# A change to a kernel

A Trainium2 kernel in raw Bass for eight cores. Each change is traced through the code before it is run; then its result is given, and at the end why.

## The inputs

From the reference program:

~~~python
D_MODEL = 1024
BATCH = 2
SEQ = 8192
DEPTH = 1
HEAD_DIM = 64
GRID_W = 64
NA_HEADS = 8
NA_KH_MAX = 8
NA_KW = 16
NA_QCB = NA_KW
NA_SPAN = 2 * NA_KW
SW_HEADS = 8
SW_KV_HEADS = 2
SW_WINDOW = 128
SW_BLOCK = 128
T5_BUCKETS = 32
T5_MAX_DIST = 128
FFN_HIDDEN = -(-8 * D_MODEL // (3 * 256)) * 256
A_W = NA_HEADS * HEAD_DIM
B_QW = SW_HEADS * HEAD_DIM
B_KVW = SW_KV_HEADS * HEAD_DIM
IN_WIDTHS = [A_W, A_W, A_W, B_QW, B_KVW, B_KVW, D_MODEL, D_MODEL]
IN_WIDTH = sum(IN_WIDTHS)
IN_SPLITS = list(np.cumsum(IN_WIDTHS)[:-1])
RMS_EPS = 1e-6
NEG_INF = -1e30
def setup_inputs(seed: int = 0) -> dict:
    key = jax.random.key(seed)
    ks = jax.random.split(key, 18)
    f32 = jnp.float32
    def w(k, shape, fan_in):
        return jax.random.normal(k, shape, f32) * fan_in ** -0.5
    def gain(k, shape):
        return 1.0 + 0.05 * jax.random.normal(k, shape, f32)
    return {
        "x": jax.random.normal(ks[0], (BATCH, SEQ, D_MODEL), f32),
        "norm_mix": gain(ks[1], (DEPTH, D_MODEL)),
        "w_in": w(ks[2], (DEPTH, D_MODEL, IN_WIDTH), D_MODEL),
        "q_norm_a": gain(ks[3], (DEPTH, HEAD_DIM)),
        "k_norm_a": gain(ks[4], (DEPTH, HEAD_DIM)),
        "rpb_a": 0.1 * jax.random.normal(ks[5], (DEPTH, 2 * NA_KH_MAX - 1, 2 * NA_KW - 1, NA_HEADS), f32),
        "q_norm_b": gain(ks[6], (DEPTH, HEAD_DIM)),
        "k_norm_b": gain(ks[7], (DEPTH, HEAD_DIM)),
        "sink_b": 1.0 + 0.5 * jax.random.normal(ks[8], (DEPTH, SW_HEADS), f32),
        "t5_table": 0.1 * jax.random.normal(ks[9], (T5_BUCKETS, SW_HEADS), f32),
        "w_branch_a": w(ks[10], (DEPTH, A_W, D_MODEL), A_W),
        "w_branch_b": w(ks[11], (DEPTH, B_QW, D_MODEL), B_QW),
        "w_out": w(ks[12], (DEPTH, D_MODEL, D_MODEL), D_MODEL),
        "norm_ffn": gain(ks[13], (DEPTH, D_MODEL)),
        "w_gate": w(ks[14], (DEPTH, D_MODEL, FFN_HIDDEN), D_MODEL),
        "w_up": w(ks[15], (DEPTH, D_MODEL, FFN_HIDDEN), D_MODEL),
        "w_down": w(ks[16], (DEPTH, FFN_HIDDEN, D_MODEL), FFN_HIDDEN),
    }
~~~

## The kernel

This version passes the check below. Parts that the changes do not touch are left out, as marked.

~~~python
import numpy as np
import concourse.bass as bass
import concourse.mybir as mybir
from concourse.bass_utils import run_bass_kernel_spmd
F32 = mybir.dt.float32
BF16 = mybir.dt.bfloat16
AF = mybir.ActivationFunctionType
ALU = mybir.AluOpType
AX = mybir.AxisListType
NCORES = 8
D = 1024
T = 8192
TOK = 2048
NT = 16
NE = 20
# ... lines 16 to 20 left out
MYBASE = 17920
SB_TOP = 229376
TOTAL = SB_TOP - MYBASE
_TILE_ORDER = np.arange(128).reshape(2, 8, 8).transpose(1, 0, 2).reshape(128)
def _t5_bucket(rel):
    half = 16
# ... lines 27 to 33 left out
def _build_tabA(rpb, s):
# ... lines 35 to 40 left out
    for v, cb in enumerate([0, 1, 3]):
# ... lines 42 to 45 left out
        dc = np.clip(kc[:, None] - qc[None, :], -15, 15) + 15
        for i in range(5):
# ... lines 48 to 50 left out
            if (i == 3 and s == 0) or (i == 4 and s == 3):
                ok = np.ones((128, 64), dtype=bool)
            vals = rpb[np.clip(dr + 7, 0, 14), dc, :]
            vals = np.where((ok & colok)[:, :, None], vals, np.float32(NEG))
            for hh in range(2):
                out[:, v, hh, :, i, :] = np.transpose(vals[:, :, order[hh]], (0, 2, 1))
    return np.ascontiguousarray(out.reshape(128, 6 * HS))
def _build_tabB(t5):
    out = np.full((3, 128, 8, 128), NEG, dtype=np.float32)
    k = _TILE_ORDER[:, None]
    q = _TILE_ORDER[None, :]
    for jb in range(3):
        rel = (jb - 1) * 128 + k - q
        ok = np.abs(rel) <= 128
        vals = t5[_t5_bucket(rel), :]
        vals = np.where(ok[:, :, None], vals, np.float32(NEG))
        out[jb] = np.transpose(vals, (0, 2, 1))
    return np.ascontiguousarray(np.transpose(out, (1, 0, 2, 3)).reshape(128, 3 * 1024))
def build_program():
    nc = bass.Bass("TRN2", target_bir_lowering=False)
    PE, DVE, ACT, POOL, SP = nc.tensor, nc.vector, nc.scalar, nc.gpsimd, nc.sync
    def din(name, shape, dt=F32):
        return nc.dram_tensor(name, list(shape), dt, kind="ExternalInput").ap()
    xe = din("xe", [NE * 128, D])
    w_grp = {"vA": din("w_va", [128, 4096]), "kA": din("w_ka", [128, 4096]), "qA": din("w_qa", [128, 4096]),
# ... lines 76 to 87 stand in the diff
    w_y = din("w_y", [8, 128, 1024])
    w_out = din("w_out", [128, 8192])
    w_gu = din("w_gu", [NFC, 128, 2048])
    w_dn = din("w_dn", [NFC, 128, 1024])
# ... lines 92 to 94 left out
    def at(name, shape, dt, rel):
        nbytes = int(np.prod(shape[1:])) * (4 if dt == F32 else 2)
        assert rel % 32 == 0, (name, rel)
        assert rel + nbytes <= TOTAL, (name, rel, nbytes, TOTAL)
        return nc.alloc_sbuf_tensor_at(name, list(shape), dt, offset=MYBASE + rel)
# ... lines 100 to 103 left out
    VB = at("VB", [128, 18, 2, 65], BF16, 70144)
    tabBsb = at("tabBsb", [128, 3, 1024], BF16, 74848)
    ZA = 80992
# ... lines 107 to 129 stand in the diff
    grow = at("grow", [1, D], F32, Z1 + 20480)
# ... lines 131 to 137 stand in the diff
    ZS = ZQ + 16384
    sq = [at("sq%d" % i, [128, 16, 65], F32, ZS + 4160 * i) for i in range(2)]
    qn = [at("qn%d" % i, [128, 1024], BF16, ZS + 8320 + 2048 * i) for i in range(3)]
    TAIL = ZS + 16384
    ssq = [at("ssq%d" % i, [128, 16], F32, TAIL + 64 * i) for i in range(3)]
    rstd = [at("rstd%d" % i, [128, 16], F32, TAIL + 192 + 64 * i) for i in range(3)]
    identf = at("identf", [128, 128], F32, TAIL + 384)
    assert TAIL + 384 + 512 <= CB
    VA = [at("VA%d" % i, [128, 10, 520], BF16, Z1 + 10400 * i) for i in range(2)]
    PT = [at("PT%d" % i, [128, 4, 320], BF16, Z1 + 20800 + 2560 * i) for i in range(6)]
    PR = [at("PR%d" % i, [128, 768], BF16, Z1 + 36160 + 1536 * i) for i in range(3)]
    ot = [at("ot%d" % i, [128, 256], BF16, Z1 + 40768 + 512 * i) for i in range(2)]
    ZG = Z1 + 42080
    wgr = [at("wgr%d" % i, [128, 8, 128], BF16, ZG + 2048 * i) for i in range(4)]
    assert ZG + 8192 + 4096 <= ZQ
# ... lines 153 to 167 left out
    assert ZF + 12288 + 2048 <= ZG
# ... lines 169 to 179 left out
    sgb = [at("sgb%d" % i, [128, 512], F32, x) for i, x in enumerate([ZB + 16384, ZS + 10240])]
    x2t = [at("x2t%d" % i, [128, D], F32, ZX + 4096 * i) for i in range(2)]
    d_at = [ZF + 12288, ZQ + 8192] + [ZO + 2048 * i for i in range(8)] + [ZX + 8192 + 2048 * i for i in range(4)]
    d_at += [ZB + 2048 * i for i in range(6)] + [CB, CB + 2048]
    WD = [at("WD%d" % j, [128, D], BF16, d_at[j]) for j in range(NFC)]
    ps = nc.alloc_psum_tensor("ps", [128, 4096], F32)
    def bank(k, n=1):
        return ps[:, 512 * k:512 * (k + n)]
    def bankbf(k, n=1):
        return ps[:, 512 * k:512 * (k + n)].bitcast(BF16)
    def sem(name):
# ... lines 191 to 204 stand in the diff
    s_va = [sem("va%d" % i) for i in range(2)]
    s_sA, s_expA, s_mulA, s_pvA = sem("sA"), sem("expA"), sem("mulA"), sem("pvA")
    s_recA, s_nA, s_otA, s_oA = sem("recA"), sem("nA"), sem("otA"), sem("oA")
    s_wg = [sem("wg%d" % i) for i in range(4)]
    s_gmm, s_tanh, s_sig = sem("gmm"), sem("tanh"), sem("sig")
    s_gst = [sem("gst%d" % i) for i in range(3)]
    s_sB, s_expB, s_mulB, s_pvB = sem("sB"), sem("expB"), sem("mulB"), sem("pvB")
    s_denB, s_recB, s_nB, s_otB, s_oB = sem("denB"), sem("recB"), sem("nB"), sem("otB"), sem("oB")
    s_wy = [sem("wy%d" % i) for i in range(8)]
    s_wout = sem("wout")
    s_gl = [sem("gl%d" % i) for i in range(6)]
    s_xl2 = [sem("xl2_%d" % i) for i in range(4)]
    s_st2 = [sem("st2_%d" % i) for i in range(4)]
    s_ya, s_yb, s_t1, s_t2, s_yadd = sem("ya"), sem("yb"), sem("t1"), sem("t2"), sem("yadd")
    s_xmm, s_res, s_sq2, s_var2, s_rs2 = sem("xmm"), sem("res"), sem("sq2"), sem("var2"), sem("rs2")
    s_h2, s_h2tr, s_h2T = sem("h2"), sem("h2tr"), sem("h2T")
    s_wgu = [sem("wgu%d" % j) for j in range(11)]
    s_wd = [sem("wd%d" % j) for j in range(6)]
    s_gu, s_silu, s_u, s_dmm, s_fin = sem("gu"), sem("silu"), sem("u"), sem("dmm"), sem("fin")
    s_x2l = [sem("x2l%d" % i) for i in range(2)]
    s_ost = [sem("ost%d" % i) for i in range(2)]
    SPAN = [0, 8, 24, 32]
    CBS = (0, 3, 1, 2)
    VAR = [0, 1, 1, 2]
# ... lines 229 to 235 stand in the diff
        return hTh, (e if e < 2 else e - 16) * 128
# ... lines 237 to 245 stand in the diff
        return 10 * (j // 4) + 3 + 2 * (j % 4)
# ... lines 247 to 255 stand in the diff
        STEPS += [("X", x // 2, x % 2), ("Y", (10 + x) // 8, (10 + x) % 8)]
    STEPS += [("X", x // 2, x % 2) for x in range(22, 32)]
    H2_AT = {STEPS.index(("X", t, 1)) + 2: t for t in range(NT)}
    TR_AT = {STEPS.index(("X", t, 1)) + 4: t for t in range(NT)}
    def pe_program():
        def x_turn(e):
            if e == 0:
                PE.wait_ge(s_ident, 1)
            PE.wait_ge(s_hs, e + 1)
            if e > 0:
                PE.wait_ge(s_hT, e)
            pT = bankbf(0)
            for c in range(8):
                ins = PE.transpose(out=pT[:, c * 128:(c + 1) * 128], in_=hb[e % 4][:, c * 128:(c + 1) * 128],
                                   identity=ident[:])
            ins.then_inc(s_xtr, 1)
# ... lines 272 to 291 stand in the diff
                if e == 1:
                    PE.wait_ge(s_w["kvB"], 16)
                ins = project(e, "kvB", bank(bk + 1)[:, 0:256])
            ins.then_inc(s_proj, 1)
# ... lines 296 to 305 stand in the diff
            ins.then_inc(s_ttr, 1)
        def q_group(tt):
# ... lines 308 to 320 stand in the diff
            if tt == 0:
                PE.wait_ge(s_w["qB"], 32)
            project(tt + 2, "qB", bank(bk + 1)).then_inc(s_proj, 1)
        def scores_A(n):
            hh, cb, kt = unitsA[n]
            q0, q1 = quads(kt)
# ... lines 327 to 334 stand in the diff
            if n < 10:
                PE.wait_ge(s_turn, NE + 2 * q1 + 2)
            for pl in range(2):
                p = 2 * hh + pl
                for par in range(2):
                    hp = 64 * par
                    k0 = kt * 256 + 4 * SPAN[cb]
                    ins = PE.matmul(bank(b0 + par)[:, pl * nq:(pl + 1) * nq],
# ... lines 343 to 346 left out
        def values_A(j):
            n = pv_unit(j)
# ... lines 349 to 355 stand in the diff
            if j % 8 == 0:
                PE.wait_ge(s_va[(j // 8) % 2], 16 * (j // 16 + 1))
            for a, k in enumerate([2 * m + 1, 2 * m + 2, 2 * m, 2 * m + 3]):
# ... lines 359 to 362 left out
                for h in range(4):
                    hd = 4 * hh + 2 * (h % 2) + h // 2
                    ins = PE.matmul(bank(bk)[:, 65 * (hd % 4):65 * (hd % 4) + 65],
                                    lhsT=PT[un % 6][:, h, c0:c0 + 128],
# ... lines 367 to 375 left out
            ins.then_inc(s_otA, 1)
        def gate(g):
# ... lines 378 to 387 stand in the diff
                ins = PE.matmul(bank(gate_bank(g)), lhsT=wgr[q % 4][:, c, :], rhs=hT[:, c, u * 512:(u + 1) * 512],
                                start=(c == 0), stop=(c == 7))
            ins.then_inc(s_gmm, 1)
        def scores_B(n):
# ... lines 392 to 397 left out
            for g in range(2):
                ins = PE.matmul(bank(b0 + g), lhsT=KBT[g * 64:(g + 1) * 64, (t + j) * 128:(t + j + 1) * 128],
                                rhs=QBT[g * 64:(g + 1) * 64, t], start=True, stop=True)
            ins.then_inc(s_sB, 1)
        def values_B(t):
            if t == 0:
                PE.wait_ge(s_oA, 32)
                PE.wait_ge(s_vb, 18)
                PE.wait_ge(s_vone2, 1)
            else:
                PE.wait_ge(s_oB, t)
            for j in range(3):
                n = 3 * t + j
                PE.wait_ge(s_mulB, n + 1)
                for h in range(8):
                    g = h // 4
                    ins = PE.matmul(bank(4 + g)[:, 65 * (h % 4):65 * (h % 4) + 65],
# ... lines 415 to 423 left out
        def branch(u, c):
# ... lines 425 to 433 left out
            for p in range(4):
                ins = PE.matmul(bank(k % 2), lhsT=WY[c][:, p, :], rhs=QAT[:, 4 * u:4 * u + 4, p, :],
# ... lines 436 to 445 left out
        def output(t, half):
# ... lines 447 to 451 left out
            x = 2 * t + half
            if x < 2:
                PE.wait_ge(s_tanh, 63 + x)
            else:
                PE.wait_ge(s_res, x - 1)
            for k in range(8):
                ins = PE.matmul(bank(6 + x % 2), lhsT=yT[u % 2][:, k, i * 128:(i + 1) * 128],
                                rhs=Wout[:, k, half * 512:(half + 1) * 512], start=(k == 0), stop=(k == 7))
# ... lines 460 to 472 left out
        PE.wait_ge(s_gv, 16)
        for half in range(2):
            ins = PE.matmul(bank(1 + half), lhsT=onesrow[:], rhs=grow[:, half * 512:(half + 1) * 512],
                            start=True, stop=True)
        ins.then_inc(s_gbc, 1)
        x_turn(0)
        for e in range(LEAD):
# ... lines 480 to 489 stand in the diff
        for tt in range(NT):
            q_group(tt)
            turn(NE - 2 + tt)
        gate(0)
        gate(1)
        turn(NE + 14)
        gate(2)
        turn(NE + 15)
# ... lines 498 to 529 left out
        for u in range(4):
            for j in range(NFC):
# ... lines 532 to 544 left out
                for c in range(8):
                    PE.matmul(bank(2 * s), lhsT=WGU[j][:, 0, c, :], rhs=hT[:, c, u * 512:(u + 1) * 512],
                              start=(c == 0), stop=(c == 7))
                for c in range(8):
                    ins = PE.matmul(bank(2 * s + 1), lhsT=WGU[j][:, 1, c, :], rhs=hT[:, c, u * 512:(u + 1) * 512],
                                    start=(c == 0), stop=(c == 7))
                ins.then_inc(s_gu, 1)
            for i in range(4):
# ... lines 553 to 556 left out
                elif tile == 1:
# ... lines 558 to 560 left out
                for c in range(2):
                    for j in range(NFC):
# ... lines 563 to 566 left out
                        ins = PE.matmul(bank(d0 + c), lhsT=uT[j][:, i * 128:(i + 1) * 128],
                                        rhs=WD[j][:, c * 512:(c + 1) * 512], start=(j == 0), stop=(j == NFC - 1))
                ins.then_inc(s_dmm, 1)
# ... lines 570 to 577 stand in the diff
            dst, c0 = hT_of(e)
            DVE.wait_ge(s_xtr, e + 1)
            DVE.tensor_copy(out=dst[:, :, c0:c0 + 128],
                            in_=bankbf(0).rearrange("p (a t) -> p a t", a=8)).then_inc(s_hT, 1)
        def reduce(m):
            nh = width(m) // 64
            DVE.wait_ge(s_sq, m + 1)
            if m >= 3:
                DVE.wait_ge(s_rstd, m - 2)
            DVE.tensor_reduce(out=ssq[m % 3][:, 0:nh], in_=sq[m % 2][:, 0:nh, :], axis=AX.X,
                              op=ALU.add).then_inc(s_red, 1)
        def normalize(m):
            w, nh, s = width(m), width(m) // 64, m % 3
            DVE.wait_ge(s_rstd, m + 1)
            if m >= 3:
                DVE.wait_ge(s_ttr, m - 2)
            DVE.tensor_tensor(
                out=qn[s][:, 0:w].rearrange("p (h d) -> p h d", d=64),
                in0=bank(proj_bank(m), 2)[:, 0:w].rearrange("p (h d) -> p h d", d=64),
                in1=rstd[s][:, 0:nh].unsqueeze(2).to_broadcast([128, nh, 64]), op=ALU.mult).then_inc(s_qn, 1)
        def weigh_A(n):
# ... lines 599 to 602 left out
            if n == 0:
                DVE.wait_ge(s_tab, 7)
# ... lines 605 to 618 left out
        def divide_A(j):
# ... lines 620 to 626 left out
            DVE.tensor_tensor(out=ot[i][:].rearrange("p (h d) -> p h d", d=64), in0=ov[:, :, 0:64],
                              in1=rdenA[i][:].unsqueeze(2).to_broadcast([128, 4, 64]),
                              op=ALU.mult).then_inc(s_nA, 1)
        def weigh_B(n):
            t, j = n // 3, n % 3
            DVE.wait_ge(s_expB, n + 1)
            if n == 0:
                DVE.wait_ge(s_tab, 10)
            if n >= 6:
                DVE.wait_ge(s_pvB, n // 3 - 1)
            DVE.tensor_tensor(out=PTb[n % 6][:], in0=PRb[n % 2][:], in1=tabBsb[:, j, :],
                              op=ALU.mult).then_inc(s_mulB, 1)
        def divide_B(t):
# ... lines 640 to 650 left out
            DVE.tensor_tensor(
                out=otb[t % 2][:].rearrange("p (r g d) -> p g r d", r=4, g=2), in0=ov[:, :, :, 0:64],
                in1=rdenB[:].rearrange("p (b h) -> p b h", b=2).unsqueeze(3).to_broadcast([128, 2, 4, 64]),
                op=ALU.mult).then_inc(s_nB, 1)
        def combine(k):
# ... lines 656 to 662 left out
            DVE.tensor_tensor(out=t1s[k % 2][:], in0=bank(k % 2), in1=gl[k % 6][:, 0:512],
                              op=ALU.mult).then_inc(s_t1, 1)
            DVE.wait_ge(s_yb, k + 1)
            DVE.tensor_tensor(out=t2s[k % 2][:], in0=bank(2 + k % 2), in1=gl[k % 6][:, 512:1024],
                              op=ALU.mult).then_inc(s_t2, 1)
        def residual(t, half):
            DVE.wait_ge(s_xmm, 2 * t + half + 1)
            if half == 0:
                DVE.wait_ge(s_xl2[t % 4], 16 * (t // 4 + 1))
            v = xt2[t % 4][:, half * 512:(half + 1) * 512]
            DVE.tensor_tensor(out=v, in0=bank(6 + half), in1=v, op=ALU.add).then_inc(s_res, 1)
        def h2_scale(t):
            DVE.wait_ge(s_rs2, t + 1)
            if t == 0:
                DVE.wait_ge(s_gv, 32)
            if t >= 2:
                DVE.wait_ge(s_h2tr, t - 1)
            DVE.scalar_tensor_tensor(out=h2b[t % 2][:], in0=xt2[t % 4][:], scalar=rs2[:, t:t + 1], in1=gvec[:],
# ... lines 681 to 717 stand in the diff
                divide_A(j)
        divide_A(31)
# ... lines 720 to 724 left out
        for i, (kind, a, b) in enumerate(STEPS):
# ... lines 726 to 734 left out
        for u in range(4):
            for j in range(NFC):
# ... lines 737 to 740 left out
                DVE.tensor_tensor(out=uT[j][:], in0=bank(2 * s + 1), in1=sgb[s][:], op=ALU.mult).then_inc(s_u, 1)
            for i in range(4):
# ... lines 743 to 745 left out
                DVE.tensor_tensor(out=x2t[tile % 2][:], in0=bank(4 + 2 * (i % 2), 2), in1=x2t[tile % 2][:],
                                  op=ALU.add).then_inc(s_fin, 1)
    def act_program():
        def x_square(e):
            ACT.wait_ge(s_xld[e % 8], 16 * (e // 8 + 1))
            if e >= 4:
                ACT.wait_ge(s_xtr, e - 3)
# ... lines 753 to 763 stand in the diff
            ACT.wait_ge(s_proj, m + 1)
            if m == 0:
                ACT.wait_ge(s_ones, 2)
            if width(m) == 640:
                ACT.activation(out=VB[:, m - 1, :, 0:64],
                               in_=bank(proj_bank(m) + 1)[:, 128:256].rearrange("p (h d) -> p h d", d=64),
                               func=AF.Copy).then_inc(s_vb, 1)
            if m >= 2:
                ACT.wait_ge(s_red, m - 1)
            ACT.activation(out=sq[m % 2][:, 0:nh, 0:64],
                           in_=bank(proj_bank(m), 2)[:, 0:w].rearrange("p (h d) -> p h d", d=64),
                           func=AF.Square).then_inc(s_sq, 1)
        def turned(m):
            pT = bankbf(turn_bank(m))
            ACT.wait_ge(s_ttr, m + 1)
            if m < NE:
                ins = ACT.activation(out=KAv[:, :, m // 2, :, m % 2, :],
                                     in_=pT[:, 0:512].rearrange("p (a b c) -> p a b c", b=8, c=16), func=AF.Copy)
                if width(m) == 640:
                    ins = ACT.activation(out=KBT[:, (m - 1) * 128:m * 128], in_=pT[:, 512:640], func=AF.Copy)
            else:
                tt = m - NE
                if tt == 0:
                    ACT.wait_ge(s_qs, 1)
                for dst, sc, c0 in ((QAT, qsA, 0), (QBT, qsB, 512)):
                    ins = ACT.activation(out=dst[:, tt],
                                         in_=pT[:, c0:c0 + 512].rearrange("p (a t) -> p a t", t=128),
                                         func=AF.Copy, scale=sc[:, 0:1])
            ins.then_inc(s_turn, 1)
        def exp_A(n):
# ... lines 794 to 798 left out
            ACT.activation(out=PR[n % 3][:, 0:4 * nq].rearrange("p (b x) -> p b x", b=2),
                           in_=bank(2 * (n % 2), 2).rearrange("p (b x) -> p b x", b=2)[:, :, 0:2 * nq],
                           func=AF.Exp).then_inc(s_expA, 1)
        def out_A(j):
# ... lines 803 to 805 left out
            ACT.activation(out=QAT[:, 4 * m:4 * m + 4, 2 * hh:2 * hh + 2, 32 * cb:32 * cb + 32].rearrange("p t a x -> p a t x"),
                           in_=bankbf(4 + j % 2)[:, 528:784].rearrange("p (a t x) -> p a t x", a=2, x=32),
                           func=AF.Copy).then_inc(s_oA, 1)
        def gate_tanh(g):
# ... lines 810 to 812 left out
            ACT.activation(out=th[g % 3][:], in_=bank(gate_bank(g)), func=AF.Tanh, scale=0.5).then_inc(s_tanh, 1)
        def exp_B(n):
# ... lines 815 to 818 left out
            ACT.activation(out=PRb[n % 2][:], in_=bank(b0, 2), func=AF.Exp).then_inc(s_expB, 1)
        def out_B(t):
            ACT.wait_ge(s_otB, t + 1)
            ACT.activation(
# ... lines 823 to 825 left out
                func=AF.Copy).then_inc(s_oB, 1)
# ... lines 827 to 834 left out
        def h2_copy(t):
            ACT.wait_ge(s_h2tr, t + 1)
            ACT.activation(out=hT[:, :, t * 128:(t + 1) * 128],
# ... lines 838 to 845 stand in the diff
                v = tabAsb[:, (k - 1) * HS:k * HS]
                ACT.activation(out=v, in_=v, func=AF.Exp).then_inc(s_tab, 1)
            else:
                if k == 7:
# ... lines 850 to 871 stand in the diff
            turned(NE - 2 + tt)
            if 1 <= tt <= 10:
                table_step(tt - 1)
        gate_tanh(0)
        gate_tanh(1)
        turned(NE + 14)
# ... lines 878 to 885 stand in the diff
                out_A(j)
            for g in GATE_AT[n]:
# ... lines 888 to 899 left out
        for i, (kind, a, b) in enumerate(STEPS):
# ... lines 901 to 906 left out
        for u in range(4):
            for j in range(NFC):
# ... lines 909 to 914 left out
                ACT.activation(out=sgb[s][:], in_=bank(2 * s), func=AF.Silu).then_inc(s_silu, 1)
    def pool_program():
        def load_w(k, part=0, parts=1):
            n = 8 // parts
            src = w_grp[k].rearrange("p (c n) -> p c n", c=8)
            POOL.dma_start(out=Wsb[k][:, part * n:(part + 1) * n, :],
                           in_=src[:, part * n:(part + 1) * n, :]).then_inc(s_w[k], 16)
        def x_rstd(e):
            POOL.wait_ge(s_stat, e + 1)
            POOL.tensor_scalar(out=rsx[:, e:e + 1], in0=ssqx[:, e:e + 1], scalar1=1.0 / D, scalar2=EPS,
                               op0=ALU.mult, op1=ALU.add).then_inc(s_var, 1)
            POOL.wait_ge(s_var, e + 1)
# ... lines 927 to 938 stand in the diff
            POOL.wait_ge(s_red, m + 1)
            if m >= 3:
                POOL.wait_ge(s_qn, m - 2)
            POOL.tensor_tensor(out=rstd[s][:, 0:nh], in0=ssq[s][:, 0:nh], in1=mhalf[:, 0:nh],
                               op=ALU.pow).then_inc(s_rstd, 1)
# ... lines 944 to 947 left out
        def gate_sig(g):
# ... lines 949 to 951 left out
            POOL.wait_ge(s_tanh, g + 1)
            if g >= 3:
                POOL.wait_ge(s_gst[g % 3], 16 * (g // 3))
            POOL.tensor_scalar(out=sg[g % 3][:], in0=th[g % 3][:], scalar1=0.5, scalar2=0.5,
                               op0=ALU.mult, op1=ALU.add).then_inc(s_sig, 1)
# ... lines 957 to 966 left out
        def x2_rstd(t):
            POOL.wait_ge(s_sq2, t + 1)
            POOL.tensor_scalar(out=rs2[:, t:t + 1], in0=ssq2[:, t:t + 1], scalar1=1.0 / D, scalar2=EPS,
                               op0=ALU.mult, op1=ALU.add).then_inc(s_var2, 1)
# ... lines 971 to 974 left out
        POOL.memset(identf[:], 0.0).then_inc(s_setp, 1)
        POOL.wait_ge(s_setp, 1)
# ... lines 977 to 1002 stand in the diff
            if e == 12:
# ... lines 1004 to 1011 stand in the diff
            rsqrt(NE + tt)
        for g in range(3):
            gate_sig(g)
        for n in range(NA):
            for g in GATE_AT[n]:
                gate_sig(g)
            if n == 8:
                POOL.wait_ge(s_turn, 36)
# ... lines 1020 to 1025 left out
        POOL.dma_start(out=Wout[:].rearrange("p c n -> p (c n)"), in_=w_out).then_inc(s_wout, 16)
# ... lines 1027 to 1031 left out
        for i, (kind, a, b) in enumerate(STEPS):
            if kind == "Y":
                y_add(8 * a + b)
            elif b == 1:
# ... lines 1036 to 1041 left out
            for u, at_step in enumerate((13, 23, 39)):
# ... lines 1043 to 1060 left out
    def sp_program():
        def x_load(e):
            if e >= 4:
                SP.wait_ge(s_hs, max(e - 5, 1))
            SP.dma_start(out=xt[e % 8][:], in_=xe[e * 128:(e + 1) * 128, :]).then_inc(s_xld[e % 8], 16)
        def v_store(e):
            SP.wait_ge(s_vev, e + 1)
# ... lines 1068 to 1074 stand in the diff
                SP.wait_ge(s_pvA, 8 * (k - 1))
            SP.dma_start(
                out=VA[k % 2][:], in_=vscr.rearrange("k b h c x -> k (b h c) x")[:, c0:c0 + 128].rearrange(
                    "k n x -> n k x")).then_inc(s_va[k % 2], 16)
        def gate_store(g):
            q, u = g // 4, g % 4
            SP.wait_ge(s_sig, g + 1)
            SP.dma_start(out=gts[u, q // 2][:, (q % 2) * 512:(q % 2) * 512 + 512],
                         in_=sg[g % 3][:]).then_inc(s_gst[g % 3], 16)
        def gate_load(k):
            u, c = k // 8, k % 8
            if k >= 6:
                SP.wait_ge(s_t2, k - 5)
            for g in (8 * c + u, 8 * c + 4 + u):
                SP.wait_ge(s_gst[g % 3], 16 * (g // 3 + 1))
            SP.dma_start(out=gl[k % 6][:], in_=gts[u, c]).then_inc(s_gl[k % 6], 16)
        def x2_load(t):
            if t >= 4:
                SP.wait_ge(s_st2[t % 4], 16 * (t // 4))
                SP.wait_ge(s_h2, t - 3)
            SP.dma_start(out=xt2[t % 4][:], in_=xe[(t + 2) * 128:(t + 3) * 128, :]).then_inc(s_xl2[t % 4], 16)
        def x2_store(t):
            SP.wait_ge(s_res, 2 * t + 2)
            SP.dma_start(out=out[t * 128:(t + 1) * 128, :], in_=xt2[t % 4][:]).then_inc(s_st2[t % 4], 16)
        def x2t_load(tile):
            if tile < 2:
                SP.wait_ge(s_st2[tile], 64)
                SP.wait_ge(s_h2, 16)
            else:
                SP.wait_ge(s_ost[tile % 2], 16 * (tile // 2))
# ... lines 1105 to 1131 stand in the diff
            gate_store(g)
        for n in range(NA):
# ... lines 1134 to 1140 left out
        SP.wait_ge(s_hs, NE)
        SP.dma_start(out=gvec[:], in_=gffn.partition_broadcast(128)).then_inc(s_gv, 16)
        SP.wait_ge(s_oA, 32)
# ... lines 1144 to 1150 left out
        for i, (kind, a, b) in enumerate(STEPS):
# ... lines 1152 to 1156 left out
            elif b == 1:
# ... lines 1158 to 1160 left out
        for tile in range(NT):
            SP.wait_ge(s_fin, tile + 1)
            SP.dma_start(out=out[tile * 128:(tile + 1) * 128, :], in_=x2t[tile % 2][:]).then_inc(s_ost[tile % 2], 16)
            if tile + 2 < NT:
                x2t_load(tile + 2)
        SP.wait_ge(s_ost[0], 128)
        SP.wait_ge(s_ost[1], 128)
# ... lines 1168 to 1176 left out
def _host_inputs(x, norm_mix, w_in, q_norm_a, k_norm_a, rpb_a, q_norm_b, k_norm_b, sink_b, t5_table,
                 w_branch_a, w_branch_b, w_out, norm_ffn, w_gate, w_up, w_down):
    f = lambda a: np.ascontiguousarray(np.asarray(a, dtype=np.float32))
    x = f(x)
    wi = f(w_in[0]).reshape(8, 128, 4352)
    def cols(a, b):
        return f(wi[:, :, a:b].transpose(1, 0, 2)).reshape(128, -1)
    qb = wi[:, :, 1536:2048].reshape(8, 128, 2, 4, 64).transpose(1, 0, 3, 2, 4)
    gt = wi[:, :, 2304:4352].reshape(8, 128, 2, 8, 128).transpose(3, 2, 1, 0, 4)
    wba = f(w_branch_a[0]).reshape(4, 128, 8, 128).transpose(2, 1, 0, 3)
    wbb = f(w_branch_b[0]).reshape(2, 4, 64, 8, 128).transpose(3, 0, 2, 1, 4).reshape(8, 128, 4, 128)
    wg = f(w_gate[0]).reshape(8, 128, NFC, 128).transpose(2, 1, 0, 3)
    wu = f(w_up[0]).reshape(8, 128, NFC, 128).transpose(2, 1, 0, 3)
    shared = {
        "w_va": cols(1024, 1536), "w_ka": cols(512, 1024), "w_qa": cols(0, 512),
        "w_qb": f(qb).reshape(128, 4096), "w_kvb": cols(2048, 2304),
        "w_gt": f(gt).reshape(16, 128, 1024),
        "w_y": f(np.stack([wba, wbb], axis=2)).reshape(8, 128, 1024),
        "w_out": f(f(w_out[0]).reshape(8, 128, D).transpose(1, 0, 2)).reshape(128, 8 * D),
# ... lines 1196 to 1204 stand in the diff
    tabAs = [_build_tabA(rpb, s) for s in range(4)]
    in_maps = []
# ... lines 1207 to 1222 stand in the diff
def kernel(**inputs):
    if "nc" not in _CACHE:
# ... lines 1225 to 1228 left out
    outp = np.empty((2, T, D), dtype=np.float32)
    for c in range(NCORES):
        b, s = c // 4, c % 4
        o = np.empty((NT, 128, D), dtype=np.float32)
        o[:, _TILE_ORDER] = res.results[c]["out"].reshape(NT, 128, D)
        outp[b, s * TOK:(s + 1) * TOK] = o.reshape(TOK, D)
    return outp
~~~

## The check

Each version is built for the chip and then run in the instruction-level simulator with its race detector on. The run must end, and the outputs must be finite and agree with the reference within bounds. A version can fail by a data race, a semaphore race, a deadlock, NaN or inf, wrong values, a read of memory that it has not written, or a refusal by the build. The simulator fills memory that was never written with NaN and refuses most reads of bytes that still belong to an earlier tile.

## Change 1, to the kernel above

~~~diff
--- before.py
+++ after.py
@@ -76,12 +76,7 @@
              "qB": din("w_qb", [128, 4096]), "kvB": din("w_kvb", [128, 2048])}
     gmix = din("gmix", [1, D])
     gffn = din("gffn", [1, D])
-    qna = din("qna", [64, 1])
-    kna = din("kna", [64, 1])
-    qnb = din("qnb", [64, 1])
-    knb = din("knb", [64, 1])
-    sink = din("sink", [1, 8])
-    vmask = din("vmask", [128, NE])
+    consts = din("consts", [128, 32])
     tabA = din("tabA", [128, 6 * HS])
     tabB = din("tabB", [128, 3 * 1024])
     w_gt = din("w_gt", [16, 128, 1024])
@@ -107,23 +102,23 @@
     tabAsb = at("tabAsb", [128, 6 * HS], BF16, ZA)
     KAT = at("KAT", [128, 4, NE * 128], BF16, ZA + 15360)
     Z1 = ZA + 35840
-    CB = TOTAL - 5088
+    CB = TOTAL - 5216
     gvec = at("gvec", [128, D], F32, CB)
     ident = at("ident", [128, 128], BF16, CB + 4096)
     SM = CB + 4096 + 256
     qsA = at("qsA", [128, 1], F32, SM)
     qsB = at("qsB", [128, 1], F32, SM + 32)
-    gtmp = at("gtmp", [128, 4], F32, SM + 64)
     sinkexp = at("sinkexp", [128, 8], F32, SM + 96)
     mhalf = at("mhalf", [128, 16], F32, SM + 128)
     ssqx = at("ssqx", [128, NE], F32, SM + 192)
     rsx = at("rsx", [128, NE], F32, SM + 288)
     ssq2 = at("ssq2", [128, NT], F32, SM + 384)
     rs2 = at("rs2", [128, NT], F32, SM + 448)
-    vms = at("vms", [128, NE], F32, SM + 512)
+    cst = at("cst", [128, 32], F32, SM + 704)
+    vms = cst[:, 12:32]
     rdenA = [at("rdenA%d" % i, [128, 4], F32, SM + 608 + 32 * i) for i in range(2)]
     rdenB = at("rdenB", [128, 8], F32, SM + 672)
-    assert SM + 704 <= TOTAL
+    assert SM + 832 <= TOTAL
     Wsb = {"vA": at("WvA", [128, 8, 512], BF16, Z1), "kA": at("WkA", [128, 8, 512], BF16, Z1 + 8192),
            "kvB": at("WkvB", [128, 8, 256], BF16, Z1 + 16384)}
     xt = [at("xt%d" % i, [128, D], F32, 4096 * i) for i in range(8)]
@@ -131,7 +126,9 @@
     onesrow = at("onesrow", [1, 128], F32, Z1 + 24576)
     hTh = at("hTh", [128, 8, 512], BF16, Z1 + 36864)
     hb = [at("hb%d" % i, [128, D], BF16, Z1 + 25600 + 2048 * i) for i in range(4)]
-    vst = [at("vst%d" % i, [128, 8, 65], BF16, Z1 + 51200 + 1056 * i) for i in range(3)]
+    NV = 5
+    vst = [at("vst%d" % i, [128, 8, 65], BF16, Z1 + (51200 + 1056 * i if i < 3 else 33792 + 1056 * (i - 3)))
+           for i in range(NV)]
     ZQ = Z1 + 54368
     Wsb["qA"] = at("WqA", [128, 8, 512], BF16, ZQ)
     Wsb["qB"] = at("WqB", [128, 8, 512], BF16, ZQ + 8192)
@@ -191,14 +188,13 @@
         return nc.alloc_semaphore(name)
     s_setp, s_ident, s_ones = sem("setp"), sem("ident"), sem("ones")
     s_xld = [sem("xld%d" % i) for i in range(8)]
-    s_gv, s_vms, s_small = sem("gv"), sem("vms"), sem("small")
-    s_gbc, s_gvec = sem("gbc"), sem("gvec")
+    s_gv, s_cst, s_gbc = sem("gv"), sem("cst"), sem("gbc")
     s_w = {k: sem("w_" + k) for k in w_grp}
     s_tabA, s_tabB = sem("tabA"), sem("tabB")
     s_stat, s_var, s_rsx, s_hs = sem("stat"), sem("var"), sem("rsx"), sem("hs")
     s_xtr, s_hT = sem("xtr"), sem("hT")
     s_vmm, s_vev, s_vone, s_vone2 = sem("vmm"), sem("vev"), sem("vone"), sem("vone2")
-    s_vst = [sem("vst%d" % i) for i in range(3)]
+    s_vst = [sem("vst%d" % i) for i in range(NV)]
     s_proj, s_vb, s_sq, s_red = sem("proj"), sem("vb"), sem("sq"), sem("red")
     s_rstd, s_qn, s_ttr, s_turn, s_qs = sem("rstd"), sem("qn"), sem("ttr"), sem("turn"), sem("qs")
     s_tab, s_zero = sem("tab"), sem("zero")
@@ -229,7 +225,7 @@
     NA, NB, NGATE = 80, 48, 64
     unitsA = [(hh, cb, kt) for cb in CBS for hh in range(2) for kt in range(10)]
     KAv = KAT[:].rearrange("p a (k b x c) -> p a k b x c", b=8, x=2, c=16)
-    VONES = (0, 1, 2, 3, 4, 18, 19)
+    VONES = (0, 1, 5, 6, 18, 19)
     def hT_of(e):
         if 2 <= e <= 17:
             return hT, (e - 2) * 128
@@ -237,9 +233,9 @@
     def width(m):
         return 1024 if m >= NE else 640 if 1 <= m <= 18 else 512
     def proj_bank(m):
-        return 2 * ((m - NE) % 3) if m >= NE else 1 + 2 * (m % 2)
+        return (3, 1, 6)[(m - NE) % 3] if m >= NE else 0 if m == 19 else 1 + 2 * (m % 2)
     def turn_bank(m):
-        return 6 + (m - NE) % 2 if m >= NE else 6
+        return 5 * ((m - NE) % 2) if m >= NE else 5
     def quads(kt):
         return max(kt - 2, 0), min(kt, 7)
     def pv_unit(j):
@@ -247,9 +243,14 @@
     PV_AT = {n: [j for j in range(32) if pv_unit(j) + 2 == n] for n in range(NA)}
     OT_AT = {n: [j for j in range(32) if pv_unit(j) + 4 == n] for n in range(NA)}
     GATE_AT = {n: range(3 + 29 * n // NA, 3 + 29 * (n + 1) // NA) for n in range(NA)}
-    LEAD = 3
+    LEAD = 5
+    FRONT = {}
+    for e in range(NE):
+        if e % 4 != 3:
+            FRONT[e] = LEAD + len(FRONT)
+    assert len(FRONT) == NE - LEAD and all(e <= FRONT[e] for e in FRONT)
     def gate_bank(g):
-        return 2 + g if g < 3 else 6 + g % 2
+        return 1 + g if g < 2 else 6 + g % 2
     GATE_B = {n: range(33 + 31 * n // NB, 33 + 31 * (n + 1) // NB) for n in range(NB)}
     STEPS = [("Y", 0, c) for c in range(8)] + [("Y", 1, 0), ("Y", 1, 1)]
     for x in range(22):
@@ -272,20 +273,22 @@
         def project(e, group, pb):
             src, c0 = hT_of(e)
             for c in range(8):
+                if e == 0 and group == "vA" and c % 4 == 0:
+                    PE.wait_ge(s_w["vA"], 16 + 4 * c)
                 ins = PE.matmul(pb, lhsT=src[:, c, c0:c0 + 128], rhs=Wsb[group][:, c, :], start=(c == 0), stop=(c == 7))
             return ins
         def v_group(e):
             PE.wait_ge(s_hT, e + 1)
-            if e == 0:
-                PE.wait_ge(s_w["vA"], 16)
             if e >= 2:
                 PE.wait_ge(s_vev, e - 1)
-            project(e, "vA", bank(5 + 2 * (e % 2))).then_inc(s_vmm, 1)
+            project(e, "vA", bank(6 + e % 2)).then_inc(s_vmm, 1)
         def k_group(e):
             bk = proj_bank(e)
             if e == 0:
                 PE.wait_ge(s_w["kA"], 16)
-            if e >= 2:
+            if e == 19:
+                PE.wait_ge(s_hT, NE)
+            elif e >= 2:
                 PE.wait_ge(s_qn, e - 1)
             ins = project(e, "kA", bank(bk))
             if width(e) == 640:
@@ -296,10 +299,10 @@
         def turn(m):
             pT = bankbf(turn_bank(m))
             PE.wait_ge(s_qn, m + 1)
-            if m == NE + 1:
-                PE.wait_ge(s_vev, NE)
-            elif m > 0:
-                PE.wait_ge(s_turn, m if m <= NE else m - 1)
+            if 0 < m < NE:
+                PE.wait_ge(s_turn, m)
+            elif m > NE:
+                PE.wait_ge(s_turn, m - 1)
             for c in range(width(m) // 128):
                 ins = PE.transpose(out=pT[:, c * 128:(c + 1) * 128], in_=qn[m % 3][:, c * 128:(c + 1) * 128],
                                    identity=ident[:])
@@ -308,13 +311,12 @@
             bk = proj_bank(NE + tt)
             if tt == 0:
                 PE.wait_ge(s_hT, NE)
-                PE.wait_ge(s_qn, 19)
+                PE.wait_ge(s_qn, 18)
                 PE.wait_ge(s_w["qA"], 32)
             elif tt == 1:
-                PE.wait_ge(s_qn, 20)
+                PE.wait_ge(s_qn, 19)
             elif tt == 2:
-                PE.wait_ge(s_qn, 20)
-                PE.wait_ge(s_vev, 19)
+                PE.wait_ge(s_vev, NE)
             else:
                 PE.wait_ge(s_qn, NE + tt - 2)
             project(tt + 2, "qA", bank(bk))
@@ -327,8 +329,10 @@
             nq = 64 * (q1 - q0 + 1)
             b0 = 2 * (n % 2)
             if n == 0:
+                PE.wait_ge(s_turn, 35)
+                PE.wait_ge(s_tanh, 1)
+            elif n == 1:
                 PE.wait_ge(s_qn, 36)
-            elif n == 1:
                 PE.wait_ge(s_tanh, 2)
             else:
                 PE.wait_ge(s_expA, n - 1)
@@ -349,7 +353,7 @@
             hh, cb, kt = unitsA[n]
             m, base, bk = j % 4, n - kt, 4 + j % 2
             if j < 2:
-                PE.wait_ge(s_tanh, 3)
+                PE.wait_ge(s_turn, 36)
                 PE.wait_ge(s_zero, 1)
             else:
                 PE.wait_ge(s_oA, j - 1)
@@ -378,10 +382,8 @@
             q, u = g // 4, g % 4
             if u == 0:
                 PE.wait_ge(s_wg[q % 4], 16 * (q // 4 + 1))
-            if g < 3:
-                PE.wait_ge(s_qn, 35 if g == 2 else 34)
-            elif g < 5:
-                PE.wait_ge(s_turn, 36 if g == 3 else 35)
+            if g < 4:
+                PE.wait_ge(s_qn, 35 if g >= 2 else 34)
             else:
                 PE.wait_ge(s_tanh, g - 1)
             for c in range(8):
@@ -480,10 +482,10 @@
             x_turn(e + 1)
             v_group(e)
         for e in range(NE):
-            if e + LEAD + 1 < NE:
-                x_turn(e + LEAD + 1)
-            if e + LEAD < NE:
-                v_group(e + LEAD)
+            if e in FRONT:
+                if FRONT[e] + 1 < NE:
+                    x_turn(FRONT[e] + 1)
+                v_group(FRONT[e])
             if e >= 2:
                 turn(e - 2)
             k_group(e)
@@ -570,8 +572,6 @@
     def dve_program():
         def h_scale(e):
             DVE.wait_ge(s_rsx, e + 1)
-            if e == 0:
-                DVE.wait_ge(s_gvec, 2)
             DVE.scalar_tensor_tensor(out=hb[e % 4][:], in0=xt[e % 8][:], scalar=rsx[:, e:e + 1], in1=gvec[:],
                                      op0=ALU.mult, op1=ALU.mult).then_inc(s_hs, 1)
         def h_copy(e):
@@ -681,37 +681,43 @@
                                      op0=ALU.mult, op1=ALU.mult).then_inc(s_h2, 1)
         DVE.wait_ge(s_setp, 2)
         DVE.tensor_copy(out=ident[:], in_=identf[:]).then_inc(s_ident, 1)
+        DVE.wait_ge(s_gbc, 1)
+        DVE.tensor_copy(out=gvec[:], in_=bank(1, 2))
         h_scale(0)
         for e in range(LEAD + 1):
             h_copy(e)
             h_scale(e + 1)
         for e in range(NE):
-            if e + LEAD + 2 < NE:
-                h_scale(e + LEAD + 2)
-            if e + LEAD + 1 < NE:
-                h_copy(e + LEAD + 1)
+            if e in FRONT:
+                if FRONT[e] + 2 < NE:
+                    h_scale(FRONT[e] + 2)
+                if FRONT[e] + 1 < NE:
+                    h_copy(FRONT[e] + 1)
             if e >= 1:
                 normalize(e - 1)
             reduce(e)
             if e == 1:
-                DVE.wait_ge(s_small, 144)
-                DVE.scalar_tensor_tensor(out=qsA[:], in0=gtmp[:, 0:1], scalar=8.0, in1=gtmp[:, 1:2],
+                DVE.wait_ge(s_cst, 16)
+                DVE.scalar_tensor_tensor(out=qsA[:], in0=cst[:, 0:1], scalar=8.0, in1=cst[:, 1:2],
                                          op0=ALU.mult, op1=ALU.mult)
-                DVE.scalar_tensor_tensor(out=qsB[:], in0=gtmp[:, 2:3], scalar=8.0, in1=gtmp[:, 3:4],
+                DVE.scalar_tensor_tensor(out=qsB[:], in0=cst[:, 2:3], scalar=8.0, in1=cst[:, 3:4],
                                          op0=ALU.mult, op1=ALU.mult).then_inc(s_qs, 1)
-                DVE.wait_ge(s_vms, 16)
                 DVE.tensor_copy(out=VB[:, :, :, 64:65],
                                 in_=vms[:, 1:19].unsqueeze(2).unsqueeze(3).to_broadcast([128, 18, 2, 1])
                                 ).then_inc(s_vone2, 1)
         for tt in range(NT):
             reduce(NE + tt)
             normalize(NE - 1 + tt)
+            if tt == 2:
+                DVE.wait_ge(s_proj, NE)
+                for i in (3, 4):
+                    DVE.wait_ge(s_vst[i], 16 * len(range(i, NE, NV)))
+            if 2 <= tt < 8:
+                DVE.memset(PT[tt - 2][:, :, 0:64], 0.0)
+                ins = DVE.memset(PT[tt - 2][:, :, 256:320], 0.0)
+                if tt == 7:
+                    ins.then_inc(s_zero, 1)
         normalize(NE + 15)
-        DVE.wait_ge(s_proj, NE)
-        for i in range(6):
-            DVE.memset(PT[i][:, :, 0:64], 0.0)
-            ins = DVE.memset(PT[i][:, :, 256:320], 0.0)
-        ins.then_inc(s_zero, 1)
         for n in range(NA):
             weigh_A(n)
             for j in PV_AT[n]:
@@ -753,11 +759,11 @@
             ACT.activation(out=hb[e % 4][:], in_=xt[e % 8][:], func=AF.Square,
                            accum_out=ssqx[:, e:e + 1]).then_inc(s_stat, 1)
         def v_copy(e):
-            i = e % 3
+            i = e % NV
             ACT.wait_ge(s_vmm, e + 1)
-            if e >= 3:
-                ACT.wait_ge(s_vst[i], 16 * (e // 3))
-            ACT.activation(out=vst[i][:, :, 0:64], in_=bank(5 + 2 * (e % 2)).rearrange("p (h d) -> p h d", d=64),
+            if e >= NV:
+                ACT.wait_ge(s_vst[i], 16 * (e // NV))
+            ACT.activation(out=vst[i][:, :, 0:64], in_=bank(6 + e % 2).rearrange("p (h d) -> p h d", d=64),
                            func=AF.Copy).then_inc(s_vev, 1)
         def square(m):
             w, nh = width(m), width(m) // 64
@@ -838,8 +844,8 @@
                            in_=bankbf(4 + t % 2).rearrange("p (a t) -> p a t", a=8), func=AF.Copy).then_inc(s_h2T, 1)
         def table_step(k):
             if k == 0:
-                ACT.wait_ge(s_small, 144)
-                ACT.activation(out=sinkexp[:], in_=sinkexp[:], func=AF.Exp).then_inc(s_tab, 1)
+                ACT.wait_ge(s_cst, 16)
+                ACT.activation(out=sinkexp[:], in_=cst[:, 4:12], func=AF.Exp).then_inc(s_tab, 1)
             elif k < 7:
                 if k == 1:
                     ACT.wait_ge(s_tabA, 16)
@@ -850,22 +856,18 @@
                     ACT.wait_ge(s_tabB, 16)
                 v = tabBsb[:, k - 7, :]
                 ACT.activation(out=v, in_=v, func=AF.Exp).then_inc(s_tab, 1)
-        ACT.wait_ge(s_gbc, 1)
-        for half in range(2):
-            ACT.activation(out=gvec[:, half * 512:(half + 1) * 512], in_=bank(1 + half),
-                           func=AF.Copy).then_inc(s_gvec, 1)
         for e in range(4):
             x_square(e)
         for e in range(LEAD):
             v_copy(e)
             x_square(e + 4)
         for e in range(NE):
-            if e + LEAD < NE:
-                v_copy(e + LEAD)
+            if e in FRONT:
+                v_copy(FRONT[e])
             if e >= 2:
                 turned(e - 2)
-            if e + LEAD + 4 < NE:
-                x_square(e + LEAD + 4)
+            if e in FRONT and FRONT[e] + 4 < NE:
+                x_square(FRONT[e] + 4)
             square(e)
         for tt in range(NT):
             square(NE + tt)
@@ -878,8 +880,8 @@
         gate_tanh(2)
         turned(NE + 15)
         ACT.wait_ge(s_hT, NE)
-        for i in range(3):
-            ACT.wait_ge(s_vst[i], 16 * len(range(i, NE, 3)))
+        for i in range(NV):
+            ACT.wait_ge(s_vst[i], 16 * len(range(i, NE, NV)))
         for n in range(NA):
             exp_A(n)
             for j in OT_AT[n]:
@@ -927,12 +929,12 @@
             POOL.tensor_tensor(out=rsx[:, e:e + 1], in0=rsx[:, e:e + 1], in1=mhalf[:, 0:1],
                                op=ALU.pow).then_inc(s_rsx, 1)
         def v_ones(e):
-            if e >= 3:
-                POOL.wait_ge(s_vst[e % 3], 16 * (e // 3))
+            if e >= NV:
+                POOL.wait_ge(s_vst[e % NV], 16 * (e // NV))
             if e == 0:
-                POOL.wait_ge(s_vms, 16)
-                POOL.wait_ge(s_ones, 5)
-            POOL.tensor_copy(out=vst[e % 3][:, :, 64:65],
+                POOL.wait_ge(s_cst, 16)
+                POOL.wait_ge(s_ones, 2 + NV)
+            POOL.tensor_copy(out=vst[e % NV][:, :, 64:65],
                              in_=vms[:, e:e + 1].unsqueeze(1).to_broadcast([128, 8, 1])).then_inc(s_vone, 1)
         def rsqrt(m):
             nh, s = width(m) // 64, m % 3
@@ -977,26 +979,27 @@
         POOL.affine_select(out=identf[:], in_=identf[:], pattern=[[-1, 128]], compare_op=ALU.not_equal, fill=1.0,
                            base=0, channel_multiplier=1).then_inc(s_setp, 1)
         POOL.memset(mhalf[:], -0.5).then_inc(s_setp, 2)
-        load_w("vA")
+        load_w("vA", 0, 2)
+        load_w("vA", 1, 2)
+        load_w("kA")
+        load_w("kvB")
         for i in range(2):
             POOL.memset(sq[i][:, :, 64:65], 64.0 * EPS).then_inc(s_ones, 1)
-        for i in range(3):
+        for i in range(NV):
             POOL.memset(vst[i][:, :, 64:65], 1.0).then_inc(s_ones, 1)
         POOL.wait_ge(s_setp, 4)
-        x_rstd(0)
-        x_rstd(1)
-        load_w("kA")
-        x_rstd(2)
-        x_rstd(3)
-        load_w("kvB")
+        for e in range(4):
+            x_rstd(e)
         for e in range(LEAD):
-            v_ones(e)
+            if e in VONES:
+                v_ones(e)
             x_rstd(e + 4)
         for e in range(NE):
-            if e + LEAD + 4 < NE:
-                x_rstd(e + LEAD + 4)
-            if e + LEAD in VONES:
-                v_ones(e + LEAD)
+            if e in FRONT:
+                if FRONT[e] + 4 < NE:
+                    x_rstd(FRONT[e] + 4)
+                if FRONT[e] in VONES:
+                    v_ones(FRONT[e])
             rsqrt(e)
             if 2 <= e < 10 and e % 2 == 0:
                 load_w("qA" if e < 6 else "qB", (e // 2 - 1) % 2, 2)
@@ -1004,8 +1007,8 @@
                 POOL.dma_start(out=tabAsb[:], in_=tabA).then_inc(s_tabA, 16)
                 POOL.dma_start(out=tabBsb[:].rearrange("p a b -> p (a b)"), in_=tabB).then_inc(s_tabB, 16)
         POOL.wait_ge(s_proj, NE)
-        for i in range(3):
-            POOL.wait_ge(s_vst[i], 16 * len(range(i, NE, 3)))
+        for i in range(NV):
+            POOL.wait_ge(s_vst[i], 16 * len(range(i, NE, NV)))
         for q in range(3):
             load_wg(q)
         for tt in range(NT):
@@ -1068,7 +1071,7 @@
             if e in VONES:
                 SP.wait_ge(s_vone, VONES.index(e) + 1)
             SP.dma_start(out=vscr[e // 2, :, e % 2],
-                         in_=vst[e % 3][:].rearrange("p h d -> p (h d)")).then_inc(s_vst[e % 3], 16)
+                         in_=vst[e % NV][:].rearrange("p h d -> p (h d)")).then_inc(s_vst[e % NV], 16)
         def va_load(k):
             c0 = 4 * SPAN[CBS[k]]
             if k >= 2:
@@ -1105,27 +1108,22 @@
             SP.dma_start(out=x2t[tile % 2][:], in_=out[tile * 128:(tile + 1) * 128, :]).then_inc(s_x2l[tile % 2], 16)
         x_load(0)
         SP.dma_start(out=grow[:], in_=gmix).then_inc(s_gv, 16)
+        SP.dma_start(out=cst[:], in_=consts).then_inc(s_cst, 16)
         x_load(1)
-        SP.dma_start(out=vms[:], in_=vmask).then_inc(s_vms, 16)
-        x_load(2)
-        x_load(3)
-        for k, src in enumerate([qna, kna, qnb, knb]):
-            SP.dma_start(out=gtmp[0:64, k:k + 1], in_=src).then_inc(s_small, 16)
-            SP.dma_start(out=gtmp[64:128, k:k + 1], in_=src).then_inc(s_small, 16)
-        SP.dma_start(out=sinkexp[:], in_=sink.partition_broadcast(128)).then_inc(s_small, 16)
-        for e in range(4, 8):
+        SP.wait_ge(s_w["vA"], 16)
+        for e in range(2, 8):
             x_load(e)
         for e in range(LEAD):
             v_store(e)
             x_load(e + 8)
         for e in range(NE):
-            if e + LEAD < NE:
-                v_store(e + LEAD)
-            if e + LEAD + 8 < NE:
-                x_load(e + LEAD + 8)
+            if e in FRONT:
+                v_store(FRONT[e])
+                if FRONT[e] + 8 < NE:
+                    x_load(FRONT[e] + 8)
         SP.wait_ge(s_proj, NE)
-        for i in range(3):
-            SP.wait_ge(s_vst[i], 16 * len(range(i, NE, 3)))
+        for i in range(NV):
+            SP.wait_ge(s_vst[i], 16 * len(range(i, NE, NV)))
         va_load(0)
         va_load(1)
         for g in range(3):
@@ -1196,9 +1194,6 @@
         "w_gu": f(np.stack([wg, wu], axis=2)).reshape(NFC, 128, 2048),
         "w_dn": f(w_down[0]).reshape(NFC, 128, D),
         "gmix": f(norm_mix[0]).reshape(1, D), "gffn": f(norm_ffn[0]).reshape(1, D),
-        "qna": f(q_norm_a[0]).reshape(64, 1), "kna": f(k_norm_a[0]).reshape(64, 1),
-        "qnb": f(q_norm_b[0]).reshape(64, 1), "knb": f(k_norm_b[0]).reshape(64, 1),
-        "sink": f(sink_b[0]).reshape(1, 8),
         "tabB": _build_tabB(f(t5_table)),
     }
     rpb = f(rpb_a[0])
@@ -1207,16 +1202,19 @@
     for c in range(NCORES):
         b, s = c // 4, c % 4
         xe = np.zeros((NE * 128, D), dtype=np.float32)
-        valid = np.zeros((128, NE), dtype=np.float32)
+        consts = np.zeros((128, 32), dtype=np.float32)
+        for i, a in enumerate((q_norm_a, k_norm_a, q_norm_b, k_norm_b)):
+            consts[:, i] = np.tile(f(a[0]).reshape(64), 2)
+        consts[:, 4:12] = f(sink_b[0]).reshape(1, 8)
         for e in range(NE):
             r0 = 32 * s - 4 + 2 * e
             if r0 < 0 or r0 >= 128:
                 continue
             xe[e * 128:(e + 1) * 128] = x[b, r0 * 64:r0 * 64 + 128][_TILE_ORDER]
-            valid[:, e] = 1.0
+            consts[:, 12 + e] = 1.0
         m = dict(shared)
         m["xe"] = xe
-        m["vmask"] = valid
+        m["consts"] = consts
         m["tabA"] = tabAs[s]
         in_maps.append(m)
     return in_maps
~~~

### Trace

1. The diff, hunk by hunk.
- Inputs: six small inputs become `consts` [128,32], held in `cst` at SM+704. `vms` becomes a slice of it. CB moves down 128 bytes.
- `vst` goes from 3 to `NV`=5 slots, the new ones at Z1+33792 and Z1+34848.
- Semaphores: `s_vms`, `s_small` and `s_gvec` go; `s_cst` comes.
- VONES, `proj_bank`, `turn_bank` and `gate_bank` change. LEAD becomes 5 and `FRONT` is added.
- PE: a split wait on `s_w["vA"]`, v banks 6/7, k 19 in bank 0, and new waits in turn, q_group, scores_A, values_A and gate.
- DVE: copies `gvec` itself, and moves the PT memsets into the q loop.
- ACT: `gvec` copies removed, NV slots, sink read from `cst`.
- POOL: vA loaded in two halves, kA and kvB earlier.
- SP: a `cst` load, and a wait on `s_w["vA"]` before x_load(2).
- Host: builds `consts`.

2. Space. TOTAL = 229376-17920 = 211456, so CB = 206240 (a multiple of 32). SM = CB+4352, and SM+832 = CB+5184 against the 5216 available. `rdenB` ends at SM+704, where `cst` starts. Z1 = 116832, ZQ = 171200, ZS = 187584, TAIL = 203968, and TAIL+896 = 204864, below CB. The new vst slots end at Z1+35888, between hb's end (Z1+33792) and hTh (Z1+36864). All of it fits.

3. FRONT. The keys are e with e%4≠3, 15 of them, with values 5 to 19: 0→5, 4→8, 9→12, 18→19. The assertion holds. In the lead PE reaches x_turn(5) and v_group(4), while DVE reaches h_copy(5) and h_scale(6). At e=0 PE does x_turn(6), which needs `s_hs`≥7 and `s_hT`≥6; both were given in the lead. ACT's x_square(8) needs `s_xtr`≥5, given by x_turn(4). SP's x_load(12) needs `s_hs`≥7, also in the lead. At e=18, v_group(19) is last, with x_turn(19) done at e=17. No cycle appears here.

4. PSUM banks of the projections. Does any bank get a new writer before its reader is done? For m<19 the pairs are (1,2) and (3,4), guarded by `s_qn`≥m-1. k 19 writes bank 0 after `s_hT`≥20, so the last h_copy has read it. Query tt=0 takes banks 3,4, last held by m=17: `s_qn`≥18. tt=1 takes 1,2, last m=18: `s_qn`≥19. tt=2 takes 6,7: `s_vev`≥20. tt=3 returns to 3,4 with `s_qn`≥21. These match.

5. Turn banks. turn(20) writes bank 0, which normalize(19) reads; its `PE.wait_ge(s_qn, m + 1)` is 21, so that read is past. turn(21) writes bank 5 after `s_turn`≥20, so turned(19) is done. Later turns wait `s_turn`≥m-1, which covers m-2 in the same bank.

6. Value slots and ones. VONES=(0,1,5,6,18,19): slot 0 gets its mask at e=0 and is rewritten at 5, slot 1 at 1 and 6, slots 3 and 4 at 18 and 19. Can v_store(2) send slot 2 before its memset? SP has already waited `s_vone`≥2, and v_ones(0) waited `s_ones`≥2+5=7, so all memsets were complete. Reuse waits such as `16 * (e // NV)` give 48 for e=18. The order holds.

7. PT memsets at tt=2 to 7. PT[5] covers Z1+33600 to 36160, over hb[3] and the new vst slots. The waits `s_proj`≥20 and `s_vst[3]`, `s_vst[4]`≥64 (four stores each) precede them, and x_turn(19) comes before k_group(19) on PE. `s_zero` is incremented by the last memset. Closed.

8. The `gvec` copy. `DVE.tensor_copy(out=gvec[:], in_=bank(1, 2))` carries no increment, and h_scale(0) reads `in1=gvec[:]` next on DVE. Between them stands `DVE.wait_ge(s_rsx, 1)`, which comes from POOL through ACT's x_square(0) and says nothing about the copy. With the `s_gvec` wait removed, no completion order stands between them. The Trainium skill's VectorE page says that the drain does not make a same-engine read after write safe, and that the tail may be read stale. No line closes this; it is a possible race. Bank 1 against k_group(0) is safe, since PE waits for h_copy(0), which follows the copy.

9. The vA weight. POOL issues `load_w("vA", 0, 2)` and `load_w("vA", 1, 2)` back to back, each with `.then_inc(s_w[k], 16)` on the same semaphore. PE then runs, for e=0, `PE.wait_ge(s_w["vA"], 16 + 4 * c)`: 16 at c=0 and 32 at c=4. Does 16 mean that half 0 has landed? The skill's DMA page says that each of the 16 engines posts its own +1, that they finish independently, and that with two DMAs in flight on one semaphore a wait for the first 16 may be met by the second's early increments. For instance 10 from half 0 and 6 from half 1 make 16, with half 0's other six shares absent. POOL has no wait between the two issues, and one queue does not order completion.

10. Could some other wait on PE's path close it? Before v_group(0), PE has waited on `s_gv`, `s_ident`, `s_hs`, `s_hT` and `s_gbc`; none of them depends on vA landing. SP's new `SP.wait_ge(s_w["vA"], 16)` before x_load(2) has the same defect. PE's x_turn(1) needs only x_load(1), which stands before that wait. In any case 16 is the ambiguous value itself.

11. How does the loading of qA and qB differ? They are also sent in two parts, but PE waits for 32, the whole sum, which only both completions can reach. `s_cst` has one DMA. `s_gv` reaches 32 only from a DMA issued after `s_hs`≥NE, when the first is long consumed. So the intermediate wait on vA stands alone. Its consequence is that the matmuls of c=0..3 may read a part of `Wsb["vA"]` not yet written.

12. Remaining places. `gate_bank` gives 1, 2, 6, 7. Gates 0 and 1 wait `s_qn`≥34, and gates 2 and 3 wait 35: query tt=13 used (1,2) with s_qn 34, tt=14 used (6,7) with 35. Closed. scores_A n=0 writes banks 0 and 1 after `s_turn`≥35 (turn 34, bank 0) and `s_tanh`≥1; n=1 writes 2,3 after `s_qn`≥36 and `s_tanh`≥2. values_A j=1 takes bank 5 after `s_turn`≥36. These hold.

13. Weighing. The layout, bank and slot rotations close. Two faults remain: the unsignalled `gvec` copy, whose judgement depends on how strictly one DVE queue is treated, and the wait for 16 on a semaphore fed by two DMAs in flight, which is ambiguous on every schedule since the increments can mix. SP meets that wait right after its first loads. The forecast is a semaphore race on `s_w["vA"]`, with a data race as the next likeliest report.

Verdict before the run: it fails with a semaphore race (chance of passing: 8 in 100).

### Result

The version failed with a semaphore race.

~~~text
SemaphoreRace: SP (I-10594) waits for semaphore $114 w_vA >= 16, which can be met by Pool (I-9955) (incremented it to 16) and also by Pool (I-9956) (incremented it to 32): on hardware the wait may pass after either.
~~~

## Trying a fix

Step 9 found it: w_vA >= 16, here SP's wait, is fed by both Pool halves, I-9955 and I-9956; PE's first wait shares it. Each half needs its own semaphore to keep the split. Step 8's `gvec` copy lacks completion order and is mended too.

~~~diff
--- before.py
+++ after.py
@@ -189,6 +189,7 @@
     s_setp, s_ident, s_ones = sem("setp"), sem("ident"), sem("ones")
     s_xld = [sem("xld%d" % i) for i in range(8)]
-    s_gv, s_cst, s_gbc = sem("gv"), sem("cst"), sem("gbc")
+    s_gv, s_cst, s_gbc, s_gvec = sem("gv"), sem("cst"), sem("gbc"), sem("gvec")
     s_w = {k: sem("w_" + k) for k in w_grp}
+    s_wv2 = sem("w_vA_hi")
     s_tabA, s_tabB = sem("tabA"), sem("tabB")
     s_stat, s_var, s_rsx, s_hs = sem("stat"), sem("var"), sem("rsx"), sem("hs")
@@ -275,5 +276,5 @@
             for c in range(8):
                 if e == 0 and group == "vA" and c % 4 == 0:
-                    PE.wait_ge(s_w["vA"], 16 + 4 * c)
+                    PE.wait_ge(s_w["vA"] if c == 0 else s_wv2, 16)
                 ins = PE.matmul(pb, lhsT=src[:, c, c0:c0 + 128], rhs=Wsb[group][:, c, :], start=(c == 0), stop=(c == 7))
             return ins
@@ -683,5 +684,6 @@
         DVE.tensor_copy(out=ident[:], in_=identf[:]).then_inc(s_ident, 1)
         DVE.wait_ge(s_gbc, 1)
-        DVE.tensor_copy(out=gvec[:], in_=bank(1, 2))
+        DVE.tensor_copy(out=gvec[:], in_=bank(1, 2)).then_inc(s_gvec, 1)
+        DVE.wait_ge(s_gvec, 1)
         h_scale(0)
         for e in range(LEAD + 1):
@@ -921,5 +923,6 @@
             src = w_grp[k].rearrange("p (c n) -> p c n", c=8)
             POOL.dma_start(out=Wsb[k][:, part * n:(part + 1) * n, :],
-                           in_=src[:, part * n:(part + 1) * n, :]).then_inc(s_w[k], 16)
+                           in_=src[:, part * n:(part + 1) * n, :]).then_inc(
+                               s_wv2 if k == "vA" and part == 1 else s_w[k], 16)
         def x_rstd(e):
             POOL.wait_ge(s_stat, e + 1)
~~~

Each vA semaphore now has one DMA and one total, 16, so SP and PE at c=0 wait for the first half alone, and PE at c=4 for the second. qA and qB still sum to 32. The `gvec` read waits for its copy. No wait cycle appears, since Pool issues both halves before its x waits. Two more semaphores are the small count risk; a hidden fault in the new bank or slot rotation is the larger one. Chance of passing: 86 in 100.

The patched version passed the check.

The run confirms that the patched version passes the check; it was not run on a chip. The patch cures the fault: each wait for 16 now has one source, and the load stays split. It adds `s_wv2` and brings back `s_gvec`, which the change had removed; the rest of the change stays. The `s_gvec` order was never run without the semaphore split or the other way round, so neither hunk is proven alone. No other place to mend shows in the printed lines.

## Why change 1 failed

The rule comes from the message and from the Trainium skill's DMA page: the 16 engines finish independently, and two DMAs in flight on one semaphore can mix their increments, so only the full sum shows that a part has landed. Before the change vA was one DMA, and 16 was its full sum.

By that page a chip could be harmed: PE could multiply with rows of `Wsb["vA"]` not yet written (not run). The SP wait itself guards no bytes of vA; it only delays `x_load(2)` and what follows it on SP.

The trace in hindsight. The forecast was right. Step 9 decided it, and step 10 named the very SP wait that the message reports.

Step 10 is false in one item of its list: PE raises `s_gbc` with `ins.then_inc(s_gbc, 1)` and does not wait on it before `v_group(0)`. Its conclusion stands, since none of the other waits listed there depends on vA.

The recounted sums agree: CB 206240, Z1 116832, TAIL+896 = 204864, 15 entries in FRONT, four stores each for slots 3 and 4.

Step 8's unsignalled `gvec` copy was a second likely fault. The patched version orders it with a wait on `s_gvec`, but no run tested it alone, so whether the check would have reported it is not shown. Step 12 rests partly on left-out lines of the score and value loops.

To carry over. When a change splits one load into two DMAs that can be in flight together, check every wait on their shared semaphore: of its counts, only the full sum shows that a given part has landed; a semaphore for each part also tells them apart. A wait for the first 16 would be sound if the second DMA were issued only after that wait, or after the first DMA had completed. When a copy moves to the engine of its reader, check that its completion wait moves with it.
